# A change to a kernel

A Trainium2 kernel in raw Bass. Each change is traced through the code before it is run; then its result is given, and at the end why.

## The inputs

From the reference program:

~~~python
D_MODEL = 2048
BATCH = 1
SEQ = 256
DEPTH = 1
HG_HEADS = 8
HG_KDIM = 128
HG_VDIM = 128
HG_QF = HG_HEADS * HG_KDIM
HG_WIDTH = HG_HEADS * HG_VDIM
HG_CHUNK = 64
AT_HEADS = 16
AT_KV_HEADS = 2
AT_HEAD_DIM = 64
AT_GROUP = AT_HEADS // AT_KV_HEADS
AT_WIDTH = AT_HEADS * AT_HEAD_DIM
AT_KV_WIDTH = AT_KV_HEADS * AT_HEAD_DIM
WINDOW = 128
BLOCK = 128
D_FF = 4 * D_MODEL
EPS = 1e-6
SPLIT_SIZES = (HG_QF, HG_QF, HG_WIDTH, HG_WIDTH, AT_WIDTH, AT_KV_WIDTH, AT_KV_WIDTH, D_MODEL, D_MODEL)
D_IN = sum(SPLIT_SIZES)
N_DIFF_HEADS = 8
DIFF_QK_DIM = 64
DIFF_V_DIM = 2 * DIFF_QK_DIM
N_DSA_HEADS = 8
DSA_HEAD_DIM = 128
N_IDX_HEADS = 16
IDX_DIM = 64
INDEX_TOPK = 256
D_FF_2 = ((8 * D_MODEL // 3 + 255) // 256) * 256
ROPE_THETA = 500000.0
ROPE_FRACTION = 4
Q_BLOCK = 128
ADA_CHUNKS = 6
RMS_EPS = 1e-6
DIFF_Q = N_DIFF_HEADS * 2 * DIFF_QK_DIM
DIFF_K = N_DIFF_HEADS * 2 * DIFF_QK_DIM
DIFF_V = N_DIFF_HEADS * DIFF_V_DIM
DSA_Q = N_DSA_HEADS * DSA_HEAD_DIM
IDX_K = IDX_DIM
def setup_inputs(seed=0):
    out = dict(first_inputs(seed))
    for name, value in second_inputs(seed + 1).items():
        if name != "x":
            out[name + "_2"] = value
    return out
def setup_inputs(seed=0):
    import zlib
    import numpy as np
    out = dict(_drawn_inputs(seed))
    spreads = {}
    factors = {'q_norm': 3.48,
     'k_norm': 3.366,
     'sinks': 6.792,
     'g_attn_pre_2': 3.259,
     'g_attn_post_2': 4.676,
     'g_ffn_pre_2': 3.479,
     'g_ffn_post_2': 4.841,
     'lambda_q1_2': 64.0,
     'lambda_k1_2': 200.0,
     'lambda_q2_2': 4.103,
     'g_diff_sub_2': 5.543}
    for name, (base, spread) in spreads.items():
        noise = np.random.default_rng([zlib.crc32(name.encode()), seed]).standard_normal(out[name].shape)
        drawn = base * np.exp(spread * noise) if base else spread * noise
        out[name] = __import__('jax').numpy.asarray(drawn.astype(out[name].dtype))
    for name, factor in factors.items():
        out[name] = (out[name] * factor).astype(out[name].dtype)
    return out
~~~

## The kernel

This version passes the check below. Parts that the changes do not touch are left out, as marked.

~~~python
from contextlib import ExitStack
import numpy as np
import concourse.bass as bass
from concourse import mybir
F32 = mybir.dt.float32
F32R = mybir.dt.float32r
I32 = mybir.dt.int32
ACT = mybir.ActivationFunctionType
ALU = mybir.AluOpType
AX = mybir.AxisListType
P = 128
T = 256
D = 2048
ND = D // P
D_FF = 8192
D_FF2 = 5632
EPS = 1e-6
# ... lines 18 to 23 stand in the diff
    0, 16, 32, 48, 64, 80, 96, 112, 120, 121, 122, 123)
NCOL = 124
# ... lines 26 to 30 left out
        self.step = before.step + len(before.steps) if before else 0
# ... lines 32 to 40 left out
N_HALVES = 2 * N_PANELS
# ... lines 42 to 48 stand in the diff
          lambda_k2_2, g_diff_sub_2, w_o_2, w_gate_2, w_up_2, w_down_2,
          k_ident, k_sel, k_spread, k_rot, k_invf, k_alibi, k_causal, k_hmask, k_scan, out, mark=lambda name, ins: ins):
    xt_spill = nc.dram_tensor("xt_spill", (P, ND * T), F32, kind="Internal").ap()
    ctx = ExitStack()
    with ctx:
        base = 16512
        def at(name, shape, dt, kb):
            return nc.alloc_sbuf_tensor_at(name, shape, dt, offset=base + int(kb * 1024))
# ... lines 57 to 59 left out
        hs = at("hs", [P, ND, 2 * T], F32R, 64)
        xt = at("xt", [P, ND, T], F32, 96)
        ada_w = at("ada_w", [P, 2, 1024], F32, 112)
# ... lines 63 to 68 stand in the diff
        oat = at("oat", [P, 8, 2 * T], F32R, 140)
        te = at("te", [P, 4, T], F32, 172)
        ts = at("ts", [P, 4, T], F32, 176)
        gt = at("gt", [P, 4, T], F32, 180)
# ... lines 73 to 79 stand in the diff
        sel = at("sel", [P, 2, 38], F32, 199.5)
# ... lines 81 to 84 left out
        rows1 = at("rows1", [96, P], F32, 202.5)
        rows2 = at("rows2", [NCOL, P], F32, 203)
        cols = at("cols", [P, NCOL + 96], F32, 203.5)
        mod = at("mod", [P, 96], F32, 204.5)
        sm_cols = at("sm_cols", [P, 256], F32, 205)
        lam_in = at("lam_in", [P, 4, 64], F32, 206)
        ada_ring1 = [ada_w[:, 0, :], ada_w[:, 1, :], ada_more1[:, 0, :], ada_more1[:, 1, :]]
        ada_ring2 = [ada_w[:, 0, :], ada_w[:, 1, :], ada_more2[:, 0, :], ada_more2[:, 1, :]]
        bada = cols[:, NCOL:NCOL + 96]
        csil = sm_cols[:, 0:16]
        lbc, omlb = sm_cols[:, 16:24], sm_cols[:, 24:32]
        eps = sm_cols[:, 32:33]
        half_pi = sm_cols[:, 33:34]
        qgain = sm_cols[:, 34:35]
        gdiff = sm_cols[:, 35:36]
        neglam = sm_cols[:, 36:37]
        lamd = sm_cols[:, 38:40]
# ... lines 102 to 107 stand in the diff
        gf = sm_cols[:, 112:128]
        mx = sm_cols[:, 128:144].rearrange("p (b n) -> p b n", b=2)
# ... lines 110 to 113 left out
        m8 = sm_cols[:, 208:224].rearrange("p (b n) -> p b n", b=2)
        iw = sm_cols[:, 224:256].rearrange("p (b n) -> p b n", b=2)
# ... lines 116 to 120 left out
        hmask = at("hmask", [P, T], I32, 120)
        scan1 = at("scan1", [P, T], F32, 121)
        dl = at("dl", [P, 4, 4], F32, 122)
# ... lines 124 to 139 stand in the diff
        red = at("red", [P, T], F32, 183)
        ps = ctx.enter_context(nc.psum_tensor("ps", [P, 8, 512], F32))
        sems = {}
        def sem(name):
            if name not in sems:
                sems[name] = ctx.enter_context(nc.semaphore(name))
            return sems[name]
        raw_loaded = [sem(f"raw_loaded{i}") for i in range(RAW_SLOTS)]
        wh_ready, wl_ready, half_used = sem("wh_ready"), sem("wl_ready"), sem("half_used")
# ... lines 149 to 155 stand in the diff
            return v[:, k0:k0 + (kt or v.shape[1]), :]
# ... lines 157 to 160 left out
        def _(sp):
            slots = raw[:].rearrange("p s (k n) -> p s k n", k=KT_PANEL)
            def load(p, slot, parts):
                sp.wait_ge(wl_ready, 2 * p + 2)
                for n, (c0, width, src) in enumerate(parts):
                    inc = 16 if n < len(parts) - 1 else PANEL_INC - 16 * n
# ... lines 167 to 173 stand in the diff
# ... lines 174 to 237 left out
            sp.wait_ge(sem("out_rows"), 8)
            sp.dma_start(out[0].rearrange("(t p) d -> p t d", p=P), xout[:]).then_inc(sem("out_stored"), 16)
            sp.wait_ge(sem("out_stored"), 16)
# ... lines 241 to 255 stand in the diff
                      + [(Z_AK, 0, 8, feat(C_KN))] + [(Z_HI + 2 * j, 1, 2 * j, feat(C_HG)) for j in range(4)]
# ... lines 257 to 264 left out
        def half(m):
# ... lines 266 to 272 stand in the diff
                   k=lambda g, m: z[half(m), Z_AK + g // 2, :],
# ... lines 274 to 276 left out
        DIFF = dict(groups=4, sm=smw2, pt=pt2, outs=2, tiles=2, free="out_hi", steps=8, s=vsems("diff"),
# ... lines 278 to 314 left out
            pool.wait_ge(sem("setup_funcs"), 3)
            with pool.Fori(0, 2) as chunk:
                ada_chunk(chunk, ada_ring1)
            pool.wait_ge(sem("hs_lo"), ND * (FILL_MIXED + 1))
# ... lines 319 to 324 left out
        def _(pe):
# ... lines 326 to 364 left out
            def norm_sums(k, t):
                if k in AT_ONCE:
                    for j in range(4):
                        pe.wait_ge(sem("squared"), 4 * k + j + 1)
                        for i in range(4):
                            mm = nc.tensor.matmul(ps[:, bank(t, 0), 0:T], ones[:], sq[:, j % 2, i, :],
                                                  start=(j == 0 and i == 0), stop=(j == 3 and i == 3))
                        mm.then_inc(sem("squares_read"), 1)
                else:
                    pe.wait_ge(tile_summed, 4 * t + 4)
                    pe.wait_ge(sem("squares_folded"), 2 * AHEAD.index(k) + 2)
                    for j in range(2):
                        if j:
                            pe.wait_ge(sem("squared"), 4 * k + 4)
                        for i in range(4):
                            mm = nc.tensor.matmul(ps[:, bank(t, 0), 0:T], ones[:], sq[:, j, i, :],
                                                  start=(j == 0 and i == 0), stop=(j == 1 and i == 3))
                    mm.then_inc(sem("norm_summed"), 1)
# ... lines 383 to 401 left out
            def attention(v):
                s, sm, pt, outs = v["s"], v["sm"], v["pt"], v["outs"]
                def scores(g):
                    if g:
# ... lines 406 to 412 stand in the diff
                    pe.wait_ge(s["weighted"], 8 * (g + 1))
# ... lines 414 to 423 stand in the diff
                    for o in range(outs):
                        dst = v["out"](g, o)
# ... lines 426 to 432 left out
                for g in range(v["groups"]):
                    turn(g)
# ... lines 435 to 460 stand in the diff
            step(40, 0, 10, 0, FULL[:3], from_hs, between=query_sums)
# ... lines 462 to 533 left out
                     split=(sem("hs_lo"), ND * FILL_MIXED) if s == 0 else None)
# ... lines 535 to 539 left out
                         split=(sem("hs_lo"), ND * FILL_FFN) if s == 0 else None)
# ... lines 541 to 549 left out
                         split=(sem("hs_lo"), ND * FILL_A) if s == 0 else None)
# ... lines 551 to 583 left out
            for g in range(4):
                if g:
# ... lines 586 to 594 stand in the diff
# ... lines 595 to 602 left out
                         split=(sem("hs_lo"), ND * FILL_ATT) if s == 0 else None)
# ... lines 604 to 610 left out
                         split=(sem("hs_lo"), ND * FILL_F) if s == 0 else None)
# ... lines 612 to 628 left out
        def _(act):
            def feed(h, dp):
                if h >= N_HALVES:
                    return
                slot, q = (h // 2) % RAW_SLOTS, h % 2
                if q == 0:
                    act.wait_ge(raw_loaded[slot], PANEL_INC * (h // 8 + 1) + PANEL_INC // 4 * dp)
                act.wait_ge(half_used, h + 2 * dp + 1)
                nc.scalar.activation(wh[:, h % WH_SLOTS, :], raw[:, slot, HALF * q:HALF * (q + 1)], ACT.Copy
                                     ).then_inc(wh_ready, 1)
            def copy_halves(t, dt, p_end, dp, widths=(P, P, P, P)):
                last = len(widths) - 1
                for n, m in enumerate(widths):
                    if n < last:
                        act.wait_ge(tile_done, 3 * (t + dt) + n + 1)
                    else:
                        act.wait_ge(half_used, 2 * (p_end + dp) + 4)
                    act.wait_ge(tile_summed, 4 * (t + dt) + n + 5)
                    nc.scalar.activation(te[0:m, n, :], ps[0:m, bank(t, n), T:2 * T], ACT.Copy
                                         ).then_inc(half_copied, 1 if n < 3 and n < last else 4 - n)
            def square(k, j, ready, n):
                src, first, _, _ = norms[k]
                act.wait_ge(ready, n)
                if j >= 2:
                    if k in AT_ONCE:
                        act.wait_ge(sem("squares_read"), 4 * AT_ONCE.index(k) + j - 1)
                    else:
                        act.wait_ge(sem("squares_folded"), 2 * AHEAD.index(k) + j - 1)
                buf = j % 2 if k in AT_ONCE else min(j, 1)
                nc.scalar.activation(sq[:, buf, :, :], src[:, first + 4 * j:first + 4 * j + 4, :], ACT.Square
                                     ).then_inc(sem("squared"), 1)
            def norm_root(k, t):
                if k in AT_ONCE:
                    act.wait_ge(sem("squares_read"), 4 * AT_ONCE.index(k) + 4)
                else:
                    act.wait_ge(sem("norm_summed"), AHEAD.index(k) + 1)
                nc.scalar.activation(rstd[:, 0, :], ps[:, bank(t, 0), 0:T], ACT.Sqrt, bias=eps, scale=1.0 / D
                                     ).then_inc(sem("rooted"), 1)
            def last_steps(lay, t0, k, ready, n, halves=8):
                for s in range(4):
                    p = lay + halves // 2 * s
                    for h in range(halves):
                        feed(2 * p + h + 4, 0)
                        if s and h == 2:
                            square(k, s - 1, ready, n + 4 * s)
# ... lines 674 to 680 stand in the diff
                        nc.scalar.activation(ts[:, j % 4, :], ts[:, j % 4, :], ACT.Identity,
                                             bias=shift[:, j:j + 1]).then_inc(sem("shifted"), 1)
                        act.wait_ge(sem("shifted"), (ND if fill == FILL_F else 0) + j + 1)
                    nc.scalar.activation(hs[:, j, 0:T], ts[:, j % 4, :], ACT.Copy).then_inc(sem("hs_hi"), 1)
# ... lines 685 to 697 left out
            def attention(v, high):
                s, sm, pt, outs = v["s"], v["sm"], v["pt"], v["outs"]
                def exps(g):
                    act.wait_ge(s["maxed"], g + 1)
# ... lines 702 to 708 stand in the diff
                        nc.scalar.activation(es[:, g % 2, :], es[:, g % 2, :], ACT.Exp).then_inc(s["expd"], 1)
                exps(0)
                for g in range(v["groups"]):
                    if g + 1 < v["groups"]:
                        exps(g + 1)
                    for o in range(outs):
                        act.wait_ge(s["turned"], outs * g + o + 1)
                        nc.scalar.activation(pt[:, o, :], ps[:, 4 + o, 0:3 * P], ACT.Copy).then_inc(s["pt_ready"], 1)
# ... lines 717 to 736 stand in the diff
            small(invf, k_invf)
            small(rot[:], k_rot)
# ... lines 739 to 782 stand in the diff
                act.wait_ge(sem("hg_shifted"), shifted)
                nc.scalar.activation(eb[:, b, :], ea[:, b, :], ACT.Exp, scale=-1.0).then_inc(sem("hg_exp"), 1)
                nc.scalar.activation(ec[:, b, :], cum[:, lo:lo + n, :], ACT.Exp).then_inc(sem("hg_exp"), 1)
                nc.scalar.activation(ea[:, b, :], ea[:, b, :], ACT.Exp).then_inc(sem("hg_exp"), 1)
# ... lines 787 to 799 left out
                        act.wait_ge(sem("xt_spilled"), 16)
# ... lines 801 to 807 left out
                        act.wait_ge(sem("trig_made"), 6)
# ... lines 809 to 887 left out
            nc.scalar.activation(iw, ps[:, 6, 2 * P:2 * P + 32].rearrange("p (a c) -> p a c", a=2), ACT.Copy,
                                 scale=1.0 / 32).then_inc(sem("v_ready"), 1)
            attention(DIFF, lambda g, t: z[:, Z_DV + 2 * g + t, :])
            for i in range(16):
# ... lines 892 to 898 stand in the diff
# ... lines 899 to 903 left out
                nc.scalar.activation(hs[:, j, 0:T], z[:, Z_DV + j, :], ACT.Copy).then_inc(sem("hs_hi"), 1)
# ... lines 905 to 938 left out
        def _(dve):
            chain = [0]
            def link(ins):
                chain[0] += 1
                ins.then_inc(sem("dve_chain"), 1)
                dve.wait_ge(sem("dve_chain"), chain[0])
                return ins
            def feed(h, dp):
                if h >= N_HALVES:
                    return
                slot, q = (h // 2) % RAW_SLOTS, h % 2
                dve.wait_ge(wh_ready, h + 2 * dp + 1)
                nc.vector.tensor_tensor(wl[:, h % WH_SLOTS, :], raw[:, slot, HALF * q:HALF * (q + 1)],
                                        wh[:, h % WH_SLOTS, :], ALU.subtract).then_inc(wl_ready, 1)
            def total(t, dt, n, dst, m=P, inc=1):
                dve.wait_ge(half_copied, 4 * (t + dt) + n + 1)
                nc.vector.tensor_tensor(dst, ps[0:m, bank(t, n), 0:T], te[0:m, n, :], ALU.add
                                        ).then_inc(tile_summed, inc)
# ... lines 957 to 975 left out
                dve.wait_ge(sem("hs_hi"), ND * fill + j + 1)
                nc.vector.tensor_tensor(hs[:, j, T:2 * T], ts[:, j % 4, :], hs[:, j, 0:T], ALU.subtract
                                        ).then_inc(sem("hs_lo"), 1)
            def norm_fill(k, fill):
                src, first, gain, _ = norms[k]
                rstd_of(k)
                for j in range(ND + 2):
                    if j < ND:
                        if j >= 4:
                            dve.wait_ge(sem("hs_lo"), ND * fill + j - 3)
                        nc.vector.scalar_tensor_tensor(out=ts[:, j % 4, :], in0=src[:, first + j, :],
                                                       scalar=gain[:, j:j + 1], in1=rstd[:, 0, :],
                                                       op0=ALU.mult, op1=ALU.mult).then_inc(sem("hs_value"), 1)
                    if j >= 2:
                        hs_low(fill, j - 2)
# ... lines 991 to 1009 left out
            def pair_scale(ns, banks):
                for i, n in enumerate(ns):
                    t0, _, _, gain = pair_norms[n]
                    dve.wait_ge(sem("pair_spread"), n + 1)
                    nc.vector.scalar_tensor_tensor(out=z[:, t0:t0 + 2, :], in0=z[:, t0:t0 + 2, :], scalar=gain,
                                                   in1=ps[:, banks[i % len(banks)], :].rearrange(
                                                       "p (a t) -> p a t", a=2),
# ... lines 1017 to 1043 stand in the diff
                        link(nc.vector.tensor_tensor(m3, m3, sk, ALU.max))
                        link(nc.vector.tensor_tensor(e3, sk, m3, ALU.subtract))
                    nc.vector.tensor_scalar(nmx[:, b, :], mx[:, b, :], -1.0, None, ALU.mult).then_inc(s["maxed"], 1)
                def weigh(g):
# ... lines 1048 to 1052 left out
                    if v is DIFF:
                        r4 = rs[:, b, :].rearrange("p (h m a) -> p h m a", h=2, m=2)[:, :, 1, :]
# ... lines 1055 to 1067 stand in the diff
                                                               op0=ALU.mult, op1=ALU.add
                                                               ).then_inc(s["weighted"], 1)
# ... lines 1070 to 1076 stand in the diff
                def lows(g):
# ... lines 1078 to 1091 left out
            nc.vector.memset(ones[:], 1.0).then_inc(sem("consts_set"), 1)
            nc.vector.memset(eps, EPS).then_inc(sem("consts_set"), 1)
            nc.vector.memset(half_pi, float(np.pi / 2)).then_inc(sem("consts_set"), 1)
            nc.vector.memset(m8[:, 0, 0:2], 0.0).then_inc(wl_ready, 2 * RAW_SLOTS)
            nc.vector.memset(m8[:, 0, 2:4], 0.0).then_inc(half_used, WH_SLOTS)
# ... lines 1097 to 1122 stand in the diff
            for bits in (9, 11, 24):
                e = 2.0 ** (np.floor(np.log2(rest)) - bits + 1)
# ... lines 1125 to 1131 stand in the diff
                link(nc.vector.tensor_scalar(ang[:], ang[:], invf[:, w:w + 1], None, ALU.mult))
# ... lines 1133 to 1137 left out
                if w:
# ... lines 1139 to 1155 stand in the diff
            def hg_shift(lo, n):
# ... lines 1157 to 1186 left out
                        dve.wait_ge(sem("hg_masks"), 32)
# ... lines 1188 to 1281 left out
                        dve.wait_ge(sem("hs_lo"), ND * FILL_MIXED + j - 3)
# ... lines 1283 to 1380 left out
            for i in range(16):
                dve.wait_ge(sem("idx_relu"), i + 1)
# ... lines 1383 to 1390 stand in the diff
            picked = sem("picked")
            n = 0
            for _ in range(TOPK // 8):
                for find in (True, False):
                    for qt in range(2):
# ... lines 1396 to 1404 stand in the diff
            link(nc.vector.tensor_scalar(sc[:], sc[:], TAKEN / 1.5, -NEG, ALU.is_le, ALU.mult))
# ... lines 1406 to 1413 left out
                dve.wait_ge(sem("hs_hi"), ND * FILL_ATT + j + 1)
                nc.vector.tensor_tensor(hs[:, j, T:2 * T], z[:, Z_DV + j, :], hs[:, j, 0:T], ALU.subtract
                                        ).then_inc(sem("hs_lo"), 1)
# ... lines 1417 to 1457 left out
def constants():
# ... lines 1459 to 1462 left out
    for w, width in enumerate((64, 128)):
        n = width // 4
        freq = np.float32(500000.0) ** (-(np.arange(0, n, 2, dtype=f32) / f32(n)))
        for m in range(P):
# ... lines 1467 to 1469 left out
            elif d < n:
# ... lines 1471 to 1483 stand in the diff
    s, c = p[:, None], (np.arange(T) % P)[None, :]
    return dict(
        k_ident=np.eye(P, dtype=f32),
        k_sel=sel, k_spread=(np.arange(20)[:, None] == np.arange(20 * 64)[None, :] // 64).astype(f32),
        k_rot=rot, k_invf=invf, k_alibi=alibi, k_causal=causal,
        k_hmask=((s <= c) & (s // 64 == c // 64)).astype(np.int32),
        k_scan=np.broadcast_to((np.arange(T) % 64 != 0).astype(f32), (P, T)).copy(),
# ... lines 1491 to 1508 left out
~~~

## The check

Each version is built for the chip and then run in the instruction-level simulator with its race detector on. The run must end, and the outputs must be finite and agree with the reference within bounds. A version can fail by a data race, a semaphore race, a deadlock, NaN or inf, wrong values, a read of memory that it has not written, or a refusal by the build. The simulator fills memory that was never written with NaN and refuses most reads of bytes that still belong to an earlier tile.

## Change 1, to the kernel above

~~~diff
--- before.py
+++ after.py
@@ -18,6 +18,9 @@
 NEG = -1e30
 TAKEN = -3e38
 TOPK = 64
+SC = 3 * P
+QT = (slice(0, P), slice(P, SC))
+KEYS = (P, T)
 Z_HQ, Z_HF, Z_HI, Z_HG, Z_AQ, Z_AK, Z_AV, Z_MIX = 0, 8, 16, 24, 32, 40, 42, 32
 Z_DQ, Z_DK, Z_DV, Z_SQ, Z_SK, Z_SV, Z_IQ, Z_IK, Z_IW, Z_FF2 = 0, 8, 16, 24, 32, 33, 34, 42, 43, 32
 C_NMIX, C_NFFN, C_GAPRE, C_GAPOST, C_GFPRE, C_GFPOST, C_C, C_LB, C_HG, C_GD, C_QN, C_KN = (
@@ -42,7 +45,8 @@
 WH_SLOTS = 4
 RAW_SLOTS = 4
 PANEL_INC = 64
-N_SMALL = 26
+N_VECTORS = 16
+N_SMALL = 10
 def build(nc, x, norm_mix, w_in, lb_logits, hg_norm, q_norm, k_norm, sinks, w_hg_out, w_at_out,
           w_out, norm_ffn, w_up, w_down, c_2, positions_2, w_ada_2, b_ada_2, g_attn_pre_2,
           g_attn_post_2, g_ffn_pre_2, g_ffn_post_2, w_in_2, lambda_q1_2, lambda_k1_2, lambda_q2_2,
@@ -63,6 +67,7 @@
         ada_acc = at("ada_acc", [P, 1024], F32, 120)
         z = at("z", [P, 48, T], F32, 124)
         xin = at("xin", [P, 2, D], F32, 124)
+        xn = at("xn", [P, 2, D], F32, 140)
         xout = at("xout", [P, 2, D], F32, 124)
         ff = at("ff", [P, 16, 2 * T], F32R, 124)
         ohg = at("ohg", [P, 8, 2 * T], F32R, 124)
@@ -73,7 +78,7 @@
         sq = at("sq", [P, 2, 4, T], F32, 184)
         ada_more1 = at("ada_more1", [P, 2, 1024], F32, 184)
         ada_more2 = at("ada_more2", [P, 2, 1024], F32, 156)
-        mask = at("mask", [P, 2, T], F32, 192)
+        mask = at("mask", [P, SC], F32, 192)
         trig = at("trig", [P, 2, 2, T], F32, 194)
         rot = at("rot", [P, 2, P], F32, 198)
         ident = at("ident", [P, P], F32, 199)
@@ -102,6 +107,7 @@
         lame = sm_cols[:, 40:42]
         invf = sm_cols[:, 42:44]
         sink_b = sm_cols[:, 44:60]
+        x_sum, x_root = sm_cols[:, 60:62], sm_cols[:, 62:64]
         a1 = sm_cols[:, 64:80]
         ga = sm_cols[:, 80:96]
         a2 = sm_cols[:, 96:112]
@@ -124,16 +130,16 @@
         tok = at("tok", [P, 2, 4, P], F32, 172)
         att = at("att", [P, 2, T], F32, 176)
         st = at("st", [P, 2, 3, P], F32, 178)
-        smw1 = at("smw1", [P, 2, 4, 2, T], F32, 96)
+        smw1 = at("smw1", [P, 2, 4, SC], F32, 96)
         pt1 = at("pt1", [P, 4, 3 * P], F32, 112)
         vt1 = at("vt1", [P, 2, P], F32, 118)
-        smw2 = at("smw2", [P, 2, 4, 2, T], F32, 64)
+        smw2 = at("smw2", [P, 2, 4, SC], F32, 64)
         pt2 = at("pt2", [P, 4, 3 * P], F32, 80)
         vtd = at("vtd", [P, 2, 8, P], F32, 86)
         vts = at("vts", [P, 2, P], F32, 94)
-        rl = at("rl", [P, 4, 2, T], F32, 112)
-        sc = at("sc", [P, 2, T], F32, 120)
-        selm = at("selm", [P, 2, T], F32, 122)
+        rl = at("rl", [P, 4, SC], F32, 112)
+        sc = at("sc", [P, SC], F32, 120)
+        selm = at("selm", [P, SC], F32, 122)
         posi = at("posi", [P, T], I32, 180)
         ang = at("ang", [P, T], F32, 181)
         rnd = at("rnd", [P, T], F32, 182)
@@ -149,7 +155,7 @@
         tile_done, half_copied, tile_summed = sem("tile_done"), sem("half_copied"), sem("tile_summed")
         ada_loaded = [sem(f"ada_loaded{i}") for i in range(4)]
         ada_scaled, ada_used, ada_summed, ada_read = sem("ada_scaled"), sem("ada_used"), sem("ada_summed"), sem("ada_read")
-        small_loaded, x_loaded = sem("small_loaded"), sem("x_loaded")
+        vectors_loaded, small_loaded, x_loaded = sem("vectors_loaded"), sem("small_loaded"), sem("x_loaded")
         block = ctx.enter_context(nc.Block())
         def kview(w, k0=0, kt=None):
             v = w[0].rearrange("(k p) n -> p k n", p=P)
@@ -167,7 +173,8 @@
                     sp.dma_start(slots[:, slot, :, c0:c0 + width], src).then_inc(raw_loaded[slot], inc)
             def ks(v, k):
                 return v[:, KT_PANEL * k:KT_PANEL * (k + 1)]
-            sp.dma_start(xin[:], x[0].rearrange("(t p) d -> p t d", p=P)).then_inc(x_loaded, 16)
+            for t in range(2):
+                sp.dma_start(xin[:, t, :], x[0, t * P:(t + 1) * P, :]).then_inc(x_loaded, 16)
             with sp.Fori(0, 5) as i:
                 for s in range(2):
                     for k in range(4):
@@ -241,15 +248,14 @@
         def feat(i):
             return cols[:, i:i + 1]
         norms = [
-            (xt, 0, cols[:, C_NMIX:C_NMIX + ND], None),
             (xt, 0, cols[:, C_NFFN:C_NFFN + ND], None),
             (xt, 0, a1, mod[:, 0:ND]),
             (z, 0, ga, None),
             (xt, 0, a2, mod[:, 48:48 + ND]),
             (z, Z_FF2, gf, None),
         ]
-        NORM_MIX, NORM_FFN, NORM_A, NORM_MIXED, NORM_F, NORM_FF = range(6)
-        AT_ONCE = [NORM_MIX, NORM_F]
+        NORM_FFN, NORM_A, NORM_MIXED, NORM_F, NORM_FF = range(5)
+        AT_ONCE = [NORM_F]
         AHEAD = [NORM_FFN, NORM_A, NORM_MIXED, NORM_FF]
         FILL_MIX, FILL_MIXED, FILL_FFN, FILL_A, FILL_ATT, FILL_F = range(6)
         pair_norms = ([(Z_AQ + 2 * j, 0, 2 * j, qgain) for j in range(4)]
@@ -266,7 +272,7 @@
             return slice(64 * (m % 2), 64 * (m % 2) + 64)
         def vsems(name):
             return {s: sem(f"{name}_{s}") for s in (
-                "scored", "masked", "maxed", "expd", "weighted", "turned", "pt_ready", "mixed",
+                "scored", "masked", "peaked", "maxed", "expd", "weighted", "turned", "pt_ready", "mixed",
                 "out_hi", "out_lo")}
         SWA = dict(groups=4, sm=smw1, pt=pt1, outs=4, tiles=2, free="out_lo", steps=9, s=vsems("swa"),
                    q=lambda g, m, qt: z[half(m), Z_AQ + 2 * g + m // 2, qt * P:(qt + 1) * P],
@@ -406,7 +412,7 @@
                         pe.wait_ge(s["masked"], 4 * g)
                     for m in range(4):
                         for qt in range(2):
-                            mm = nc.tensor.matmul(ps[:, m, qt * T:(qt + 1) * T], v["q"](g, m, qt), v["k"](g, m),
+                            mm = nc.tensor.matmul(ps[:, m, QT[qt]], v["q"](g, m, qt), v["k"](g, m)[:, 0:KEYS[qt]],
                                                   start=True, stop=True)
                         mm.then_inc(s["scored"], 1)
                 def turn(g):
@@ -414,10 +420,10 @@
                     if g:
                         pe.wait_ge(s[v["free"]], v["tiles"] * g)
                     for o in range(outs):
-                        src = sm[:, g % 2, v["src"](o), :, :]
-                        for i, (qt, kt) in enumerate([(0, 0), (1, 0), (1, 1)]):
+                        src = sm[:, g % 2, v["src"](o), :]
+                        for i in range(3):
                             mm = nc.tensor.transpose(ps[:, 4 + o, i * P:(i + 1) * P],
-                                                     src[:, qt, kt * P:(kt + 1) * P], ident[:])
+                                                     src[:, i * P:(i + 1) * P], ident[:])
                         mm.then_inc(s["turned"], 1)
                 def mix(g):
                     pe.wait_ge(s["pt_ready"], outs * (g + 1))
@@ -435,26 +441,39 @@
                     if g + 2 < v["groups"]:
                         scores(g + 2)
                     mix(g)
-            pe.wait_ge(small_loaded, 16 * N_SMALL)
+            pe.wait_ge(vectors_loaded, 16 * N_VECTORS)
             nc.tensor.transpose(ps[:, 7, 0:96], rows1[:], ident[0:96, 0:96])
             nc.tensor.transpose(ps[:, 7, P:P + NCOL], rows2[:], ident[0:NCOL, 0:NCOL]
                                 ).then_inc(sem("vectors_turned"), 1)
-            pe.wait_ge(x_loaded, 16)
+            def x_turns(src, t, b):
+                for j in range(2):
+                    mm = nc.tensor.transpose(ps[:, b, j * T + t * P:j * T + (t + 1) * P],
+                                             src[:, t, (2 * b + j) * P:(2 * b + j + 1) * P], ident[:])
+                return mm
+            for t in range(2):
+                pe.wait_ge(x_loaded, 16 * (t + 1))
+                for b in range(8):
+                    if (t, b) == (0, 7):
+                        pe.wait_ge(sem("cols_ready"), 2)
+                    mm = x_turns(xin, t, b)
+                    if t:
+                        mm.then_inc(sem("x_turned"), 1)
+            pe.wait_ge(sem("x_normed"), 2)
             for b in range(8):
-                if b == 7:
-                    pe.wait_ge(sem("cols_ready"), 2)
-                for j in range(2):
-                    for t in range(2):
-                        mm = nc.tensor.transpose(ps[:, b, j * T + t * P:j * T + (t + 1) * P],
-                                                 xin[:, t, (2 * b + j) * P:(2 * b + j + 1) * P], ident[:])
-                mm.then_inc(sem("x_turned"), 1)
-            pe.wait_ge(sem("consts_set"), 3)
-            pe.wait_ge(sem("xt_ready"), 8)
-            norm_sums(NORM_MIX, 0)
-            with pe.Fori(0, 5) as i:
+                pe.wait_ge(sem("xt_ready"), b + 1)
+                for t in range(2):
+                    mm = x_turns(xn, t, b)
+                mm.then_inc(sem("xn_turned"), 1)
+            pe.wait_ge(sem("hs_lo"), 8)
+            for s in range(2):
+                if s:
+                    pe.wait_ge(sem("hs_lo"), ND)
+                step(4 * s, 0, s, 0, FULL, from_hs, split=(sem("hs_lo"), 0) if s == 0 else None)
+            with pe.Fori(1, 3) as i:
                 for s in range(2):
-                    step(4 * s, 8 * i, s, 2 * i, FULL, from_hs,
-                         split=(sem("hs_lo"), ND * FILL_MIX) if s == 0 else None)
+                    step(4 * s, 8 * i, s, 2 * i, FULL, from_hs)
+            for s in range(6, 10):
+                step(4 * s, 0, s, 0, FULL, from_hs)
             def query_sums():
                 pe.wait_ge(tile_summed, 4 * 11 + 4)
                 pair_sums(PN_Q, 4)
@@ -586,9 +605,9 @@
                     pe.wait_ge(sem("idx_relu"), 4 * g)
                 for m in range(4):
                     for qt in range(2):
-                        mm = nc.tensor.matmul(ps[:, m, qt * T:(qt + 1) * T],
+                        mm = nc.tensor.matmul(ps[:, m, QT[qt]],
                                               z[half(m), Z_IQ + 2 * g + m // 2, qt * P:(qt + 1) * P],
-                                              z[half(m), Z_IK, :], start=True, stop=True)
+                                              z[half(m), Z_IK, 0:KEYS[qt]], start=True, stop=True)
                     mm.then_inc(sem("idx_scored"), 1)
             pe.wait_ge(DIFF["s"]["out_hi"], 8)
             pe.wait_ge(sem("idx_relu"), 16)
@@ -674,7 +693,7 @@
                     copy_halves(t0 + s, 0, p + halves // 2, 0)
                 square(k, 3, ready, n + 16)
             def hs_high(fill, shift=None):
-                given = ND * (fill - (fill > FILL_ATT))
+                given = ND * (fill - 1 - (fill > FILL_ATT))
                 for j in range(ND):
                     act.wait_ge(sem("hs_value"), given + j + 1)
                     if shift is not None:
@@ -702,7 +721,7 @@
                     for m in range(4):
                         for qt in range(2):
                             i = 2 * m + qt
-                            p = sm[:, g % 2, m, qt, :]
+                            p = sm[:, g % 2, m, QT[qt]]
                             nc.scalar.activation(p, p, ACT.Exp, bias=nmx[:, g % 2, i:i + 1],
                                                  accum_out=su[:, g % 2, i:i + 1]).then_inc(s["expd"], 1)
                     if v is SWA:
@@ -717,20 +736,41 @@
                     for t in range(v["tiles"]):
                         act.wait_ge(s["mixed"], outs * g + (t + 1) * outs // v["tiles"])
                         nc.scalar.activation(high(g, t), ps[:, 4 + t, 0:T], ACT.Copy).then_inc(s["out_hi"], 1)
-            n_small = [0]
-            def small(dst, src):
-                n_small[0] += 1
-                act.dma_start(dst, src).then_inc(small_loaded, 16)
-            small(ident[:], k_ident)
-            small(rows1[:], b_ada_2[0].rearrange("(r p) -> r p", p=P))
+            loads = {vectors_loaded: 0, small_loaded: 0}
+            def small(dst, src, signal=small_loaded):
+                loads[signal] += 1
+                act.dma_start(dst, src).then_inc(signal, 16)
+            small(ident[:], k_ident, vectors_loaded)
+            small(rows1[:], b_ada_2[0].rearrange("(r p) -> r p", p=P), vectors_loaded)
             for c, v in ((C_NMIX, norm_mix), (C_NFFN, norm_ffn), (C_GAPRE, g_attn_pre_2),
                          (C_GAPOST, g_attn_post_2), (C_GFPRE, g_ffn_pre_2), (C_GFPOST, g_ffn_post_2),
                          (C_C, c_2), (C_LB, lb_logits), (C_HG, hg_norm), (C_GD, g_diff_sub_2)):
                 r = v.rearrange("a (r p) -> (a r) p", p=P)
-                small(rows2[c:c + r.shape[0], :], r)
+                small(rows2[c:c + r.shape[0], :], r, vectors_loaded)
             for h in range(2):
-                small(rows2[C_QN:C_QN + 1, 64 * h:64 * h + 64], q_norm)
-                small(rows2[C_KN:C_KN + 1, 64 * h:64 * h + 64], k_norm)
+                small(rows2[C_QN:C_QN + 1, 64 * h:64 * h + 64], q_norm, vectors_loaded)
+                small(rows2[C_KN:C_KN + 1, 64 * h:64 * h + 64], k_norm, vectors_loaded)
+            act.wait_ge(sem("consts_set"), 3)
+            for t in range(2):
+                act.wait_ge(x_loaded, 16 * (t + 1))
+                nc.scalar.activation(xn[:, t, :], xin[:, t, :], ACT.Square, accum_out=x_sum[:, t:t + 1]
+                                     ).then_inc(sem("x_squared"), 1)
+            act.wait_ge(sem("x_squared"), 2)
+            nc.scalar.activation(x_root, x_sum, ACT.Sqrt, bias=eps, scale=1.0 / D).then_inc(sem("x_rooted"), 1)
+            act.wait_ge(sem("vectors_turned"), 1)
+            nc.scalar.activation(cols[:, 0:NCOL], ps[:, 7, P:P + NCOL], ACT.Copy).then_inc(sem("cols_ready"), 1)
+            nc.scalar.activation(bada, ps[:, 7, 0:96], ACT.Copy).then_inc(sem("cols_ready"), 1)
+            for h in range(4):
+                feed(h, 0)
+            act.wait_ge(sem("cols_ready"), 2)
+            for j in range(ND):
+                act.wait_ge(sem("xn_turned"), j // 2 + 1)
+                nc.scalar.activation(hs[:, j, 0:T], ps[:, j // 2, (j % 2) * T:(j % 2 + 1) * T], ACT.Copy,
+                                     scale=cols[:, C_NMIX + j:C_NMIX + j + 1]).then_inc(sem("hs_hi"), 1)
+            act.wait_ge(sem("xt_ready"), 8)
+            act.dma_start(xt_spill, xt[:].rearrange("p j t -> p (j t)")).then_inc(sem("xt_spilled"), 16)
+            act.dma_start(hmask[:], k_hmask).then_inc(sem("hg_masks"), 16)
+            act.dma_start(scan1[:], k_scan).then_inc(sem("hg_masks"), 16)
             small(sel[:], k_sel)
             small(mask[:], k_alibi)
             small(posi[:], positions_2.to_broadcast([P, T]))
@@ -739,44 +779,34 @@
             small(sink_b, sinks.to_broadcast([P, 16]))
             for i, v in enumerate((lambda_q1_2, lambda_k1_2, lambda_q2_2, lambda_k2_2)):
                 small(lam_in[:, i, :], v.to_broadcast([P, 64]))
-            assert n_small[0] == N_SMALL, n_small
-            act.wait_ge(sem("vectors_turned"), 1)
-            nc.scalar.activation(cols[:, 0:NCOL], ps[:, 7, P:P + NCOL], ACT.Copy).then_inc(sem("cols_ready"), 1)
-            nc.scalar.activation(bada, ps[:, 7, 0:96], ACT.Copy).then_inc(sem("cols_ready"), 1)
-            for b in range(8):
-                act.wait_ge(sem("x_turned"), b + 1)
-                nc.scalar.activation(xt[:, 2 * b:2 * b + 2, :], ps[:, b, :].rearrange("p (a t) -> p a t", a=2),
-                                     ACT.Copy).then_inc(sem("xt_ready"), 1)
-            act.wait_ge(sem("xt_ready"), 8)
-            act.dma_start(xt_spill, xt[:].rearrange("p j t -> p (j t)")).then_inc(sem("xt_spilled"), 16)
-            act.dma_start(hmask[:], k_hmask).then_inc(sem("hg_masks"), 16)
-            act.dma_start(scan1[:], k_scan).then_inc(sem("hg_masks"), 16)
-            for h in range(4):
-                feed(h, 0)
-            act.wait_ge(sem("consts_set"), 3)
-            act.wait_ge(sem("xt_ready"), 8)
-            for j in range(4):
-                square(NORM_MIX, j, sem("xt_ready"), 8)
-            norm_root(NORM_MIX, 0)
-            hs_high(FILL_MIX)
-            act.wait_ge(sem("setup_values"), 1)
-            nc.scalar.activation(csil, cols[:, C_C:C_C + ND], ACT.Silu).then_inc(sem("setup_funcs"), 1)
-            nc.scalar.activation(lbc, lbc, ACT.Exp).then_inc(sem("setup_funcs"), 1)
-            nc.scalar.activation(lame, lamd, ACT.Exp).then_inc(sem("setup_funcs"), 1)
-            for w in range(2):
+            assert list(loads.values()) == [N_VECTORS, N_SMALL], loads
+            def setup_funcs():
+                act.wait_ge(sem("setup_values"), 1)
+                nc.scalar.activation(csil, cols[:, C_C:C_C + ND], ACT.Silu).then_inc(sem("setup_funcs"), 1)
+                nc.scalar.activation(lbc, lbc, ACT.Exp).then_inc(sem("setup_funcs"), 1)
+                nc.scalar.activation(lame, lamd, ACT.Exp).then_inc(sem("setup_funcs"), 1)
+            def trig_table(w):
                 act.wait_ge(sem("angle_ready"), w + 1)
                 nc.scalar.activation(trig[:, w, 1, :], red[:], ACT.Sin).then_inc(sem("trig_made"), 1)
                 nc.scalar.activation(trig[:, w, 0, :], red[:], ACT.Abs).then_inc(sem("trig_made"), 1)
                 act.wait_ge(sem("trig_made"), 3 * w + 2)
                 nc.scalar.activation(trig[:, w, 0, :], trig[:, w, 0, :], ACT.Sin, bias=half_pi, scale=-1.0
                                      ).then_inc(sem("trig_made"), 1)
+            for s in range(2):
+                for h in range(8):
+                    feed(8 * s + h + 4, 0)
+                    if (s, h) == (0, 7):
+                        setup_funcs()
+                    if s == 1 and h in (3, 7):
+                        trig_table(h // 4)
+                copy_halves(s, 0, 4 * s + 4, 0)
             def two_steps(lay, i, after=None):
                 for s in range(2):
                     p, t = lay.panel + 4 * s, lay.step + s
                     for h in range(8):
                         feed(2 * p + h + 4, 8 * i)
                     copy_halves(t, 2 * i, p + 4, 8 * i)
-            with act.Fori(0, 3) as i:
+            with act.Fori(1, 3) as i:
                 two_steps(L1, i)
             def hg_exps(lo, n, shifted):
                 b = slice(lo % 4, lo % 4 + n)
@@ -892,7 +922,7 @@
                 act.wait_ge(sem("idx_scored"), i + 1)
                 if i >= 4:
                     act.wait_ge(sem("idx_added"), 2 * (i - 3))
-                nc.scalar.activation(rl[:, i % 4, :, :], ps[:, i % 4, :].rearrange("p (a t) -> p a t", a=2), ACT.Relu
+                nc.scalar.activation(rl[:, i % 4, :], ps[:, i % 4, 0:SC], ACT.Relu
                                      ).then_inc(sem("idx_relu"), 1)
             act.wait_ge(DIFF["s"]["out_hi"], 8)
             pair_squares(PN_DIFF)
@@ -1017,27 +1047,28 @@
                                                    op0=ALU.mult, op1=ALU.mult).then_inc(sem("pair_normed"), 1)
             def attention(v, low=None):
                 s, sm, outs = v["s"], v["sm"], v["outs"]
-                flat = mask[:].rearrange("p a t -> p (a t)")
                 def mask_and_max(g):
                     b = g % 2
                     if g >= 2:
                         dve.wait_ge(s["turned"], outs * (g - 1))
                     for m in range(4):
                         dve.wait_ge(s["scored"], 4 * g + m + 1)
-                        dst = sm[:, b, m, :, :].rearrange("p a t -> p (a t)")
+                        dst = sm[:, b, m, :]
                         if v is SWA:
                             slope = float(np.float32(2.0) ** np.float32(-8.0 * (4 * g + m + 1) / 16))
-                            ins = nc.vector.scalar_tensor_tensor(out=dst, in0=flat, scalar=-slope, in1=ps[:, m, :],
+                            ins = nc.vector.scalar_tensor_tensor(out=dst, in0=mask[:], scalar=-slope, in1=ps[:, m, 0:SC],
                                                                  op0=ALU.mult, op1=ALU.add)
                         else:
-                            scale, add = (0.125, flat) if v is DIFF else (
-                                float(P) ** -0.5, selm[:].rearrange("p a t -> p (a t)"))
-                            ins = nc.vector.scalar_tensor_tensor(out=dst, in0=ps[:, m, :], scalar=scale, in1=add,
+                            scale, add = (0.125, mask) if v is DIFF else (float(P) ** -0.5, selm)
+                            ins = nc.vector.scalar_tensor_tensor(out=dst, in0=ps[:, m, 0:SC], scalar=scale, in1=add[:],
                                                                  op0=ALU.mult, op1=ALU.add)
                         ins.then_inc(s["masked"], 1)
                     dve.wait_ge(s["masked"], 4 * g + 4)
-                    link(nc.vector.tensor_reduce(mx[:, b, :], sm[:, b, :, :, :].rearrange("p m a t -> p (m a) t"),
-                                                 AX.X, ALU.max))
+                    for qt in range(2):
+                        ins = nc.vector.tensor_reduce(mx[:, b, :].rearrange("p (m a) -> p m a", a=2)[:, :, qt],
+                                                      sm[:, b, :, QT[qt]], AX.X, ALU.max)
+                        ins.then_inc(s["peaked"], 1)
+                    dve.wait_ge(s["peaked"], 2 * g + 2)
                     if v is SWA:
                         sk = sink_b[:, 4 * g:4 * g + 4].unsqueeze(2).to_broadcast([P, 4, 2])
                         m3, e3 = (a[:, b, :].rearrange("p (m a) -> p m a", a=2) for a in (mx, es))
@@ -1055,13 +1086,13 @@
                         link(nc.vector.tensor_scalar(r4, r4, neglam, None, ALU.mult))
                         for h in range(2):
                             for qt in range(2):
-                                p2 = sm[:, b, 2 * h + 1, qt, :]
+                                p2 = sm[:, b, 2 * h + 1, QT[qt]]
                                 i = 4 * h + 2 + qt
                                 nc.vector.tensor_scalar(p2, p2, rs[:, b, i:i + 1], None, ALU.mult
                                                         ).then_inc(s["weighted"], 1)
                         for h in range(2):
                             for qt in range(2):
-                                p1, p2 = sm[:, b, 2 * h, qt, :], sm[:, b, 2 * h + 1, qt, :]
+                                p1, p2 = sm[:, b, 2 * h, QT[qt]], sm[:, b, 2 * h + 1, QT[qt]]
                                 i = 4 * h + qt
                                 dve.wait_ge(s["weighted"], 8 * g + 2 * h + qt + 1)
                                 nc.vector.scalar_tensor_tensor(out=p1, in0=p1, scalar=rs[:, b, i:i + 1], in1=p2,
@@ -1070,7 +1101,7 @@
                     else:
                         for m in range(4):
                             for qt in range(2):
-                                p = sm[:, b, m, qt, :]
+                                p = sm[:, b, m, QT[qt]]
                                 i = 2 * m + qt
                                 nc.vector.tensor_scalar(p, p, rs[:, b, i:i + 1], None, ALU.mult
                                                         ).then_inc(s["weighted"], 1)
@@ -1097,26 +1128,39 @@
             nc.vector.memset(m8[:, 0, 4:6], 0.0).then_inc(tile_summed, 8)
             nc.vector.memset(m8[:, 0, 6:8], 0.0).then_inc(ada_used, 4)
             nc.vector.memset(m8[:, 1, 0:2], 0.0).then_inc(ada_summed, 1)
+            dve.wait_ge(sem("x_rooted"), 1)
+            link(nc.vector.reciprocal(x_root, x_root))
+            for t in range(2):
+                nc.vector.tensor_scalar(xn[:, t, :], xin[:, t, :], x_root[:, t:t + 1], None, ALU.mult
+                                        ).then_inc(sem("x_normed"), 1)
+            for b in range(8):
+                dve.wait_ge(sem("x_turned"), b + 1)
+                nc.vector.tensor_copy(xt[:, 2 * b:2 * b + 2, :], ps[:, b, :].rearrange("p (a t) -> p a t", a=2)
+                                      ).then_inc(sem("xt_ready"), 1)
             for h in range(4):
                 feed(h, 0)
-            dve.wait_ge(sem("consts_set"), 3)
-            dve.wait_ge(sem("xt_ready"), 8)
-            dve.wait_ge(sem("cols_ready"), 2)
-            norm_fill(NORM_MIX, FILL_MIX)
-            link(nc.vector.tensor_tensor(lbc, cols[:, C_LB:C_LB + 8], cols[:, C_LB:C_LB + 8], ALU.subtract))
-            link(nc.vector.tensor_tensor(lam_in[:, 0, :], lam_in[:, 0, :], lam_in[:, 1, :], ALU.mult))
-            link(nc.vector.tensor_tensor(lam_in[:, 1, :], lam_in[:, 2, :], lam_in[:, 3, :], ALU.mult))
-            link(nc.vector.tensor_reduce(lamd, lam_in[:, 0:2, :], AX.X, ALU.add))
-            nc.vector.tensor_scalar(qgain, feat(C_QN), 0.125, None, ALU.mult).then_inc(sem("setup_values"), 1)
+            for j in range(ND):
+                dve.wait_ge(sem("hs_hi"), j + 1)
+                nc.vector.scalar_tensor_tensor(out=hs[:, j, T:2 * T], in0=ps[:, j // 2, (j % 2) * T:(j % 2 + 1) * T],
+                                               scalar=cols[:, C_NMIX + j:C_NMIX + j + 1], in1=hs[:, j, 0:T],
+                                               op0=ALU.mult, op1=ALU.subtract).then_inc(sem("hs_lo"), 1)
             lam_init = 0.8 - 0.6 * float(np.exp(-0.3 * 0))
-            link(nc.vector.tensor_scalar(gdiff, feat(C_GD), 1.0 - lam_init, None, ALU.mult))
-            dve.wait_ge(sem("setup_funcs"), 3)
-            link(nc.vector.reciprocal(omlb, lbc))
-            link(nc.vector.tensor_tensor(lbc, lbc, omlb, ALU.mult))
-            link(nc.vector.tensor_tensor(lbc, lbc, lbc, ALU.subtract))
-            link(nc.vector.tensor_scalar(omlb, lbc, -1.0, 1.0, ALU.mult, ALU.add))
-            link(nc.vector.tensor_tensor(neglam, lame[:, 1:2], lame[:, 0:1], ALU.subtract))
-            link(nc.vector.tensor_scalar(neglam, neglam, -lam_init, None, ALU.add))
+            def setup_first():
+                dve.wait_ge(small_loaded, 16 * N_SMALL)
+                link(nc.vector.tensor_tensor(lbc, cols[:, C_LB:C_LB + 8], cols[:, C_LB:C_LB + 8], ALU.subtract))
+                link(nc.vector.tensor_tensor(lam_in[:, 0, :], lam_in[:, 0, :], lam_in[:, 1, :], ALU.mult))
+                link(nc.vector.tensor_tensor(lam_in[:, 1, :], lam_in[:, 2, :], lam_in[:, 3, :], ALU.mult))
+                link(nc.vector.tensor_reduce(lamd, lam_in[:, 0:2, :], AX.X, ALU.add))
+                link(nc.vector.tensor_scalar(gdiff, feat(C_GD), 1.0 - lam_init, None, ALU.mult))
+                nc.vector.tensor_scalar(qgain, feat(C_QN), 0.125, None, ALU.mult).then_inc(sem("setup_values"), 1)
+            def setup_second():
+                dve.wait_ge(sem("setup_funcs"), 3)
+                link(nc.vector.reciprocal(omlb, lbc))
+                link(nc.vector.tensor_tensor(lbc, lbc, omlb, ALU.mult))
+                link(nc.vector.tensor_tensor(lbc, lbc, lbc, ALU.subtract))
+                link(nc.vector.tensor_scalar(omlb, lbc, -1.0, 1.0, ALU.mult, ALU.add))
+                link(nc.vector.tensor_tensor(neglam, lame[:, 1:2], lame[:, 0:1], ALU.subtract))
+                link(nc.vector.tensor_scalar(neglam, neglam, -lam_init, None, ALU.add))
             two_pi = 2 * np.pi
             parts = []
             rest = two_pi
@@ -1125,7 +1169,7 @@
                 parts.append(float(np.float32(np.floor(rest / e) * e)))
                 rest -= parts[-1]
             magic = 1.5 * 2.0 ** 23
-            for w in range(2):
+            def angles(w):
                 if w:
                     dve.wait_ge(sem("angle_ready"), 1)
                 link(nc.vector.tensor_copy(ang[:], posi[:]))
@@ -1139,17 +1183,26 @@
                     dve.wait_ge(sem("trig_made"), 3)
                 nc.vector.tensor_scalar(red[:], ang[:], 3.1415925, -3.1415925, ALU.min, ALU.max
                                         ).then_inc(sem("angle_ready"), 1)
-            dve.wait_ge(sem("trig_made"), 6)
+            def to_z(i, s, t):
+                for n in range(4):
+                    total(t, 2 * i, n, z[:, 8 * i + 4 * s + n, :])
+            for s in range(2):
+                for h in range(8):
+                    feed(8 * s + h + 4, 0)
+                    if (s, h) == (0, 5):
+                        setup_first()
+                    if (s, h) == (1, 0):
+                        setup_second()
+                    if s == 1 and h in (1, 5):
+                        angles(h // 4)
+                to_z(0, s, s)
             def two_steps(lay, i, finish):
                 for s in range(2):
                     p, t = lay.panel + 4 * s, lay.step + s
                     for h in range(8):
                         feed(2 * p + h + 4, 8 * i)
                     finish(i, s, t)
-            def to_z(i, s, t):
-                for n in range(4):
-                    total(t, 2 * i, n, z[:, 8 * i + 4 * s + n, :])
-            with dve.Fori(0, 3) as i:
+            with dve.Fori(1, 3) as i:
                 two_steps(L1, i, to_z)
             def chunked(a):
                 return a.rearrange("p h (c t) -> p (h c) t", t=64)
@@ -1383,8 +1436,8 @@
                 for qt in range(2):
                     if i:
                         dve.wait_ge(sem("idx_added"), 2 * i + qt - 1)
-                    nc.vector.scalar_tensor_tensor(out=sc[:, qt, :], in0=rl[:, i % 4, qt, :],
-                                                   scalar=iw[:, qt, i:i + 1], in1=sc[:, qt, :],
+                    nc.vector.scalar_tensor_tensor(out=sc[:, QT[qt]], in0=rl[:, i % 4, QT[qt]],
+                                                   scalar=iw[:, qt, i:i + 1], in1=sc[:, QT[qt]],
                                                    op0=ALU.mult, op1=ALU.add).then_inc(sem("idx_added"), 1)
             dve.wait_ge(sem("idx_added"), 32)
             mark("score", link(nc.vector.memset(m8[:, 0, :], 0.0)))
@@ -1396,9 +1449,9 @@
                         if n >= 2:
                             dve.wait_ge(picked, n - 1)
                         if find:
-                            ins = nc.vector.max(m8[:, qt, :], sc[:, qt, :])
+                            ins = nc.vector.max(m8[:, qt, :], sc[:, QT[qt]])
                         else:
-                            ins = nc.vector.match_replace(sc[:, qt, :], m8[:, qt, :], sc[:, qt, :], TAKEN)
+                            ins = nc.vector.match_replace(sc[:, QT[qt]], m8[:, qt, :], sc[:, QT[qt]], TAKEN)
                         ins.then_inc(picked, 1)
                         n += 1
             dve.wait_ge(picked, n)
@@ -1471,13 +1524,9 @@
                 rot[m - n // 2, w, m] = 1.0
             if d < n:
                 invf[m, w] = freq[d % (n // 2)]
-    key = np.arange(T)
-    causal = np.zeros((P, 2, T), f32)
-    alibi = np.zeros((P, 2, T), f32)
-    for qt in range(2):
-        dist = (qt * P + p)[:, None] - key[None, :]
-        causal[:, qt] = np.where(dist >= 0, 0.0, NEG)
-        alibi[:, qt] = np.where((dist >= 0) & (dist < 128), dist, 3e30)
+    dist = np.concatenate([(qt * P + p)[:, None] - np.arange(KEYS[qt])[None, :] for qt in range(2)], axis=1)
+    causal = np.where(dist >= 0, 0.0, NEG).astype(f32)
+    alibi = np.where((dist >= 0) & (dist < 128), dist, 3e30).astype(f32)
     sel = np.zeros((P, 2, 38), f32)
     sel[:64, 0, 18] = sel[64:, 0, 19] = 1.0
     sel[:, 1, 18:20] = 0.5
~~~

### Trace

1. Hunks in order.
   - New `SC`=384, `QT`, `KEYS`; `N_SMALL` splits 16+10.
   - `xn` at 140 KB. `mask`, `smw1/2`, `rl`, `sc`, `selm` shrink to 384 columns per pair. `x_sum`/`x_root` take columns 60:64.
   - `vectors_loaded` is added. The x load becomes two DMAs on `x_loaded`.
   - `norms` loses its first entry. `peaked` is added. Scores and turns use packed columns.
   - PE start-up: transposes of `xin`, then `xn`, and steps partly unrolled.
   - ACT: `hs_high` count, packed exps, reordered loads, x norm, direct `hs` high, steps 0 and 1 unrolled. `rl` is packed.
   - DVE: packed attention, x norm, `hs` low, setup moved into steps 0 and 1, packed index selection. `constants` is packed.

2. Load counts. Vectors are ident, rows1, ten rows2 pieces and four q/k pieces: 16. Small is sel, mask, posi, invf, rot, `sink_b` and four lambdas: 10. The sum is the old 26. PE waits `16 * N_VECTORS`=256, every increment on that semaphore; `setup_first` waits 160, also the full total. Neither wait can be met by a partial set.

3. Space. `xin` covers 124–140 and `xn` 140–156, both inside `z`. The first `to_z` writes z[0..7] (124–132) after step matmuls that need `hs_lo`, itself after the `xn` transposes. `mask` is 1536 B at 192, below `trig` at 194. `rl` is 6144 B at 112–118. `sink_b` ends at 60 and `a1` starts at 64, so 60:64 is free among the printed names.

4. x arrival. SP issues `for t in range(2): sp.dma_start(xin[:, t, :], ...).then_inc(x_loaded, 16)` with nothing between the two. PE and ACT run `wait_ge(x_loaded, 16 * (t + 1))`, so at t=0 they wait for 16. Can 16 be met by something other than the first DMA? Both copies are in flight and together add 32. As the Trainium skill states on its DMA page, each SDMA engine posts its own increment, completion is not FIFO per issuing engine, and two in-flight DMAs sharing a semaphore can satisfy the earlier count before the earlier one has landed. For example, 10 increments from the first and 6 from the second give 16 while rows of `xin[:, 0, :]` are missing. PE then transposes `xin[:, 0]` and ACT squares it.

5. Does another line order these? PE's preceding wait is `vectors_loaded`; ACT's is `consts_set`. Neither comes from the x DMAs. SP waits on nothing between the two. The old code had one DMA and one wait of 16, so this intermediate wait is new. Printed sibling waits (`hg_masks` 32, `small_loaded` 160) use totals, and `raw_loaded`/`ada_loaded` have one semaphore per slot. The t=0 wait stays ambiguous: a semaphore race, which also leaves the `xin` read unordered.

6. x transposes. For t=0, banks 0..6 are written, then bank 7 after `cols_ready`≥2, since it holds the vectors. ACT reaches `cols_ready` through its squares and `vectors_turned`, neither needing that PE step: no cycle. For t=1, `x_turned` rises 1..8 and DVE copies bank b at b+1; matmuls complete in program order, so the t=0 half is finished too.

7. x norm. The squares write `xn` as scratch, `x_squared`≥2 precedes the Sqrt, `x_rooted` precedes the reciprocal, and `link` waits before `x_root` is used. `eps` is covered by `consts_set`≥3. PE overwrites bank b only after `xt_ready`≥b+1. `xn_turned` follows both halves.

8. `hs` fill. ACT reads bank j//2, half j%2, and raises `hs_hi`; DVE then reads the same half. At j=0 DVE can read bank 0 columns 0:256 while ACT's j=1 reads bank 0 columns 256:512, because both need only `xn_turned`≥1. Is that a conflict? The PSUM page says ScalarE and VectorE reads of one bank and quadrant collide on the chip. No printed line separates them; the next bank is the nearest boundary. This is a second, schedule-dependent hazard, read against read, which a race detector may or may not count.

9. PE steps. `hs_lo`≥8 means banks 0–3 have been read (j=0..7), and 16 covers banks 4–7. The body of `step` is left out. Trips: s=0,1; Fori i=1,2 gives t=2..5; range(6,10) gives t=6..9 with panels 24..36. All ten steps remain.

10. Deadlock in steps 0/1. DVE feeds half 9, runs `setup_first`, then feeds 10 and 11; ACT feeds 11 and waits `setup_values`: available. DVE feeds 12 and waits `setup_funcs`; ACT has run it before `copy_halves(0)`, whose `tile_summed` need of at most 8 is preset. `angles(0)` follows feed 13 and `trig_table(0)` feed 15. `angles(1)` follows feed 17, which needs only ACT feed 17 after the first table, and its `trig_made`≥3 is met. `trig_table(1)` follows feed 19, needing `half_used` 20, that is 16 used halves, all fed. No cycle.

11. Renumbering. `hs_value` no longer gets 16 from FILL_MIX, so `given` for FILL_MIXED is 0 and for FILL_FFN 16. `hs_hi` and `hs_lo` still gain 16 each from the new fill. `squares_read` counts now start at NORM_F index 0. `rstd_of` is left out.

12. Attention. Packed slices 0:128 and 128:384 give turns 0, 1, 2 equal to old (0,0), (1,0), (1,1). The two reduces each output [P,4], and `peaked`≥2g+2 guards `mx`. ACT reads `rl` from bank columns 0:384, all written. Query tile 0 has 128 keys, enough for 64 picks. The constants concatenate to [128, 384], matching the loads.

13. Ranking. Step 4 sits at the start of the kernel, is met first, and is present in every build: the count of 16 has two possible sources. Step 8 comes later and depends on whether simultaneous reads count. The rest closed on printed lines. The forecast is that the detector reports the shared `x_loaded` wait as a semaphore race.

Verdict before the run: it fails with a semaphore race (chance of passing: 17 in 100).

### Result

The version failed with a semaphore race.

~~~text
SemaphoreRace: Activation (I-12637) waits for semaphore $120 x_loaded >= 16, which can be met by SP (I-112) (incremented it to 16) and also by SP (I-113) (incremented it to 32): on hardware the wait may pass after either.
~~~

## Trying a fix

Steps 4 and 5 found this fault. I-12637 is ACT's t=0 wait `x_loaded >= 16`, which SP's I-112 or I-113 can meet; PE repeats the wait. Each half of `xin` needs its own semaphore, which keeps the split load. Printed `small_loaded` and `hg_masks` waits use totals.

~~~diff
--- before.py
+++ after.py
@@ -156,5 +156,6 @@
         ada_loaded = [sem(f"ada_loaded{i}") for i in range(4)]
         ada_scaled, ada_used, ada_summed, ada_read = sem("ada_scaled"), sem("ada_used"), sem("ada_summed"), sem("ada_read")
-        vectors_loaded, small_loaded, x_loaded = sem("vectors_loaded"), sem("small_loaded"), sem("x_loaded")
+        vectors_loaded, small_loaded = sem("vectors_loaded"), sem("small_loaded")
+        x_loaded = [sem(f"x_loaded{i}") for i in range(2)]
         block = ctx.enter_context(nc.Block())
         def kview(w, k0=0, kt=None):
@@ -175,5 +176,5 @@
                 return v[:, KT_PANEL * k:KT_PANEL * (k + 1)]
             for t in range(2):
-                sp.dma_start(xin[:, t, :], x[0, t * P:(t + 1) * P, :]).then_inc(x_loaded, 16)
+                sp.dma_start(xin[:, t, :], x[0, t * P:(t + 1) * P, :]).then_inc(x_loaded[t], 16)
             with sp.Fori(0, 5) as i:
                 for s in range(2):
@@ -452,5 +453,5 @@
                 return mm
             for t in range(2):
-                pe.wait_ge(x_loaded, 16 * (t + 1))
+                pe.wait_ge(x_loaded[t], 16)
                 for b in range(8):
                     if (t, b) == (0, 7):
@@ -753,5 +754,5 @@
             act.wait_ge(sem("consts_set"), 3)
             for t in range(2):
-                act.wait_ge(x_loaded, 16 * (t + 1))
+                act.wait_ge(x_loaded[t], 16)
                 nc.scalar.activation(xn[:, t, :], xin[:, t, :], ACT.Square, accum_out=x_sum[:, t:t + 1]
                                      ).then_inc(sem("x_squared"), 1)
~~~

With one DMA per semaphore, 16 is the full count and has a single source, so both t=0 waits and both t=1 waits name their half. One more semaphore is allocated; the message shows number 120, well under 256. The main risk is a hidden fault: the ACT and DVE reads of one PSUM bank from step 8, or an ordering in left-out code such as `rstd_of` or the `ada` loads. Passing is more likely than not. Chance of passing: 69 in 100.

The patched version failed with a data race.

~~~text
PsumBankConflict: PSUM bank conflict (core 0): DVE READ(ps) and the earlier Activation READ(ps) both use PSUM bank 0, partitions 0-31, and nothing orders them: the earlier instruction is Activation instruction #27 and engine DVE is only synchronized with Activation instructions through #26. Two engines may not access one 2048-byte PSUM bank within the same 32-partition quadrant at the same time, reads included and whether or not their bytes overlap (here partitions 0-127 on Activation and 0-127 on DVE): the bank is one single-ported RAM per partition and the hardware does not arbitrate. On trn2 the NEFF runs to completion and NRT reports TRAINIUM_NC_ERROR_TYPE_PSUM_COLLISION (NRT_EXEC_COMPLETED_WITH_ERR, code 1004), a colliding read can return corrupted data and a colliding Activation or DVE write is mostly dropped; measured for every pairing of a PE write, an Activation read or write and a DVE read or write in one block, clean across quadrants and across banks. Order the two with a semaphore wait, or put them on different banks. (neuron-cc's scheduler fences such pairs, in a pass co
~~~

### A second try, on top of the first

The run shows that the shared-semaphore fault is gone and that another one, which it hid, now shows: the bank hazard of step 8. The message, cut at its end, names DVE's read of `ps` bank 0 against Activation instruction #27, with DVE synchronized only through #26. Counted from the code, ACT issues 16 loads, two squares, the Sqrt, two column copies and four feeds, 25 in all, so #26 and #27 are its `hs` reads for j=0 and j=1. Both read bank 0, but DVE's `hs_hi` wait of `j + 1` covers only j=0. The change's direct `hs` fill set this off. DVE must wait until both halves of a bank are read: 2, 2, 4, 4 up to 16. ACT never waits on `hs_lo` there, so delaying DVE closes every such pair.

~~~diff
--- before.py
+++ after.py
@@ -1142,5 +1142,5 @@
                 feed(h, 0)
             for j in range(ND):
-                dve.wait_ge(sem("hs_hi"), j + 1)
+                dve.wait_ge(sem("hs_hi"), 2 * (j // 2) + 2)
                 nc.vector.scalar_tensor_tensor(out=hs[:, j, T:2 * T], in0=ps[:, j // 2, (j % 2) * T:(j % 2 + 1) * T],
                                                scalar=cols[:, C_NMIX + j:C_NMIX + j + 1], in1=hs[:, j, 0:T],
~~~

For every bank, both ACT reads now come before either DVE read, while ACT may move on only to later banks. The largest wait is 16, which the fill supplies, and ACT needs only `xn_turned`, `cols_ready` and earlier signals, so no cycle appears. PE still overwrites banks only after `hs_lo` covers them. The remaining risk is a fault further on, in the moved setup or in left-out lines such as `rstd_of`; passing remains more likely. Chance of passing: 77 in 100.

The patched version passed the check.

The pass bears out the added order and, with it in place, separate `x_loaded` semaphores; no run tested the `hs_hi` hunk alone, and the patched version was not run on a chip. Both patches cure their faults. Only the overlap of DVE's even-j read with ACT's odd-j read of one bank is given up, and that overlap was the fault. The wait could instead stand once per bank, before each even j.

## Why change 1 failed

The rule for the first fault comes from the message: a wait that either of two unordered increments can meet is a race. The Trainium skill's DMA page gives the hardware side, as step 4 retells. Before the change one DMA filled `xin`, and PE's one wait of 16 covered it; ACT's read of `xin` is new.

On a chip, ACT could square, and PE transpose, rows of `xin[:, 0, :]` that have not arrived. That was not run.

The second fault has its own rule, stated by the second message and by the Trainium skill's PSUM page: two engines may not access one bank in the same quadrant at once, reads and disjoint columns included, so the order must cover the whole bank. Before the change these fill lines did not exist: ACT copied each bank of transposes to `xt`, and both engines then filled `hs` from SBUF.

The trace in hindsight. The forecast was right about the first run. Step 4 decided it, and step 5 closed the escape by finding no other ordering line. Step 8 named the second hazard and left open whether the detector counts reads; the second run settles that it does. Step 13 ranked the two in the order in which the runs reported them, but its remark that step 8 depends on whether simultaneous reads count should now be read as answered. The patched version has neither fault. Steps 9 and 11 leave `step` and `rstd_of` aside as left out. Two details were wrong, and neither changes the forecast: in step 3 the first `to_z` call writes only z[0..3] (124–128), and the second writes z[4..7]; in step 8 DVE's read at j=0 needs `hs_hi`≥1, which ACT raises after its own read at j=0, and not only `xn_turned`≥1.

To carry over. When one DMA is split into several on the same semaphore, check every wait for less than the full total: unless the later DMA's increments are ordered after that wait, or after the increments that it counts, either DMA can help to satisfy it. Give each piece its own semaphore, or add such an order. When two engines access one PSUM bank in the same quadrant, reads included, order them by the bank, not by the columns each one needs.
